# Transformer layer with HGRN recurrence, relative-bias attention and gated feed-forward stages

A Trainium2 kernel in raw Bass, and a series of changes to it. Each change is traced through the code, then its result is given.

The kernel streams twelve weight segments through a ring of `RING = 4` slots. Sync loads `raw`, ScalarE makes the high part, VectorE makes the low part, and TensorE multiplies both into the two halves of `gp`. Each of these engines walks the same segments and units `j`, and side work such as `hgrn`, `norms` and `attention` is hung on chosen units through `mid`, using the four banks of `mx`. Operands are also split into high and low parts, counted by `op_hi` and `op_ready`. All order between engines comes from semaphore counts, and VectorE orders its own dependent instructions through `own.link`.

## The inputs

The reference program's inputs, by name, type and shape:

~~~text
x: float32 [1, 256, 2048]
w_in: float32 [1, 2048, 11264]
b_gate: float32 [1, 4096]
norm_mix: float32 [1, 2048]
norm_ffn: float32 [1, 2048]
hgrn_lb_logits: float32 [2, 1024]
hgrn_out_gain: float32 [1, 1024]
q_gain: float32 [1, 128]
k_gain: float32 [1, 128]
rel_bias: float32 [1, 8, 191]
w_proj_a: float32 [1, 1024, 2048]
w_proj_b: float32 [1, 1024, 2048]
w_out: float32 [1, 2048, 2048]
w_ffn_in: float32 [1, 2048, 11264]
w_ffn_out: float32 [1, 5632, 2048]
a_norm_2: float32 [1, 2048]
a_w_in_2: float32 [1, 2048, 12288]
a_v_gain_2: float32 [1, 4096]
a_w_s_2: float32 [1, 8, 128, 128]
a_b_s_2: float32 [1, 8, 128]
a_w_out_2: float32 [1, 4096, 2048]
b_norm_2: float32 [0, 2048]
b_w_in_2: float32 [0, 2048, 8192]
b_w_mix_2: float32 [0, 8, 512, 512]
b_w_out_2: float32 [0, 4096, 2048]
c_norm_2: float32 [0, 2048]
c_w_in_2: float32 [0, 2048, 8192]
c_w_mix_2: float32 [0, 4, 1024, 1024]
c_scale_2: float32 [0, 4096]
c_w_out_2: float32 [0, 4096, 2048]
final_norm_2: float32 [2048]
~~~

## The kernel

This version passes the check below. Parts that the changes do not touch are left out, as marked.

~~~python
from contextlib import ExitStack
import concourse.bass as bass
from concourse import mybir
ALU = mybir.AluOpType
ACT = mybir.ActivationFunctionType
F32 = mybir.dt.float32
F32R = mybir.dt.float32r
AX_X = mybir.AxisListType.X
P = 128
T = 256
TB = T // P
D = 2048
DT = D // P
H = 8
DH = 128
DM = H * DH
CHUNK = 64
N_REL = 191
REL_FUTURE = CHUNK - 1
FF = 5632
FT = FF // P
E2 = 4096
ET = E2 // P
G = 8
EPS = 1e-6
NEG = -3.0e38
LN_MIN = 2.0 ** -64
NB = 512
UK = 2
RING = 4
LEVELS = 8
MASKED = 7
EXT = 384
class Segment:
    def __init__(self, weights, form, steps, rows, first, stride, operand):
        self.w, self.form, self.steps, self.units = weights, form, steps, rows // (UK * P)
        self.first, self.stride = first, stride
        self.operand = operand
        self.pair = 2 * self.units
        assert self.pair % RING == 0
class Chain:
    def __init__(self, eng, sem):
        self.eng, self.sem, self.base, self.step, self.at = eng, sem, 0, 0, 0
    def value(self):
        return self.at + self.base if not self.step else self.step[0] * self.step[1] + (self.base + self.at)
    def link(self, instruction):
        instruction.then_inc(self.sem, 1)
        self.at += 1
        self.eng.wait_ge(self.sem, self.value())
    def enter(self, i, per):
        self.base, self.at, self.step = self.base + self.at, 0, (i, per)
    def leave(self, steps):
        assert self.at == self.step[1], (self.at, self.step[1])
        self.base, self.at, self.step = self.base + steps * self.step[1], 0, 0
def build(nc, x, w_in, b_gate, norm_mix, norm_ffn, lb_logits, out_gain, q_gain, k_gain, rel_bias,
# ... lines 56 to 58 left out
    with ctx:
        top = [(nc.sbuf_base + 63) // 64 * 64]
        def at(name, shape, offset, dt=F32):
            return nc.alloc_sbuf_tensor_at(name, [P] + shape, dt, offset=offset)
        def size(shape):
            n = 4
            for s in shape:
                n *= s
            return n
        def new(name, shape, dt=F32):
            offset = top[0]
            top[0] += (size(shape) + 31) // 32 * 32
            return at(name, shape, offset, dt)
# ... lines 72 to 82 left out
        KB = 1024
# ... lines 84 to 147 left out
        gp = ctx.enter_context(nc.psum_tensor("gp", [P, 2, 2, NB], F32))
        mx = ctx.enter_context(nc.psum_tensor("mx", [P, 4, NB], F32))
        ext = nc.dram_tensor("ext", [H, EXT], F32, kind="Internal").ap()
        hankel = nc.dram_tensor("hankel", [H, P, T], F32, kind="Internal").ap()
        def sem(name):
            return ctx.enter_context(nc.semaphore(name))
# ... lines 154 to 194 left out
        v_ready = sem("v_ready")
        head_ready = sem("head_ready")
        pv_done = sem("pv_done")
        o_copied = sem("o_copied")
        sq_ready = sem("sq_ready")
        ms_done = sem("ms_done")
        factors_ready = sem("factors_ready")
        factors_spread = sem("factors_spread")
        factors_used = sem("factors_used")
        qk_normed = sem("qk_normed")
        norm_part = sem("norm_part")
        hank_in = sem("hank_in")
        s_done = sem("s_done")
        max_done = sem("max_done")
# ... lines 209 to 227 left out
        S = [
# ... lines 229 to 241 left out
        QF, IV, GQK, GATES, PROJ_A, PROJ_B, OUT, FFN_IN, FFN_OUT, V_IN, UG_IN, Y_OUT = range(len(S))
        unit0, block0 = [0], [0]
        for s in S:
            unit0.append(unit0[-1] + s.steps * s.pair)
            block0.append(block0[-1] + s.steps * 2)
        OPS = {QF: DT, PROJ_A: H, PROJ_B: H, OUT: DT, FFN_IN: DT, FFN_OUT: FT, V_IN: DT, Y_OUT: ET}
        op0, n = {}, 0
        for k in range(len(S)):
            op0[k] = n
            n += OPS.get(k, 0)
        def after(k, i, units):
            return i * S[k].pair + (unit0[k] + units)
        block = ctx.enter_context(nc.Block())
        @block.sync
        def _(sp):
            for b in range(TB):
                sp.dma_start(x_tok[:, b], x[b * P:(b + 1) * P, :]).then_inc(x_in[b], 16)
            def load(k, i):
                s = S[k]
                for j in range(s.pair):
# ... lines 262 to 265 left out
                    src = s.w[u * UK * P:(u + 1) * UK * P, bass.ds(i * s.stride + c, NB)]
                    sp.dma_start(raw[:, j % RING], src.rearrange("(k p) n -> p k n", p=P)).then_inc(
                        raw_in[j % RING], 16)
            load(0, 0)
            with sp.Fori(1, S[0].steps) as i:
                load(0, i)
            for k in range(1, len(S)):
                with sp.Fori(0, S[k].steps) as i:
                    load(k, i)
            sp.wait_ge(unit_used, unit0[Y_OUT])
            sp.dma_start(gain_fin[:], final_norm.partition_broadcast(P)).then_inc(gain_in, 16)
            for b in range(TB):
# ... lines 278 to 281 left out
        def _(pool):
# ... lines 283 to 316 left out
            def head_values(h, which):
                pool.wait_ge(pv_done, h + (H * which + 1))
                pool.tensor_copy(v_head[:], val[:, which, :, bass.ds(h * DH, DH)]).then_inc(v_ready, 1)
            pool.wait_ge(pre_ready, 2)
            weigh(0, 0)
# ... lines 322 to 345 left out
        def _(act):
            own = Chain(act, act_self)
            def split(slot, use, used):
                act.wait_ge(raw_in[slot], use)
                if used is not None:
                    act.wait_ge(unit_used, used)
                act.activation(w_hi[:, slot], raw[:, slot], ACT.Copy).then_inc(hi_ready, 1)
# ... lines 353 to 365 left out
            def run(k, evac, per=0, final=False, mid=None, begin=0, end=None):
                steps = (S[k].steps if end is None else end) - final
                if steps - begin == 1 and not final:
                    step(k, begin, evac, mid=mid)
                    return
                with act.Fori(begin, steps) as i:
                    own.enter(i - begin if begin else i, per)
                    step(k, i, evac, mid=mid)
                    own.leave(steps - begin)
                if final:
                    step(k, steps, evac, last=True)
            def none(i, b):
                pass
# ... lines 379 to 381 left out
            for which, r, src, n in rows:
                act.dma_start(vec_rows[r:r + n, which], src.rearrange("(r n) -> r n", n=P)).then_inc(vec_in, 16)
            act.dma_start(p_t[0:H, REL_FUTURE + 1:REL_FUTURE + 1 + N_REL], rel_bias).then_inc(rel_in, 16)
            act.wait_ge(ones_set, 1)
# ... lines 386 to 390 left out
            for c in range(2):
                for b in range(TB):
                    if c:
                        act.wait_ge(turned, 4)
                    act.activation(wide4[:, b * D // 2:(b + 1) * D // 2], x_tok[:, b, c * D // 2:(c + 1) * D // 2],
                                   ACT.Copy, scale=rx[:, b:b + 1]).then_inc(xn_ready, 1)
                for g in range(4 * c, 4 * c + 4):
                    for m in (2 * g, 2 * g + 1):
# ... lines 399 to 401 left out
                        act.activation(a_hi[:, m], mx[:, g % 4, (m % 2) * T:(m % 2 + 1) * T], ACT.Copy,
                                       scale=col(GAIN_MIX + m)).then_inc(op_hi, 1)
            for n in range(RING):
                split(n, 16, None)
            for g in range(8):
                act.wait_ge(turned, 9 + g)
                act.activation(x_t[:, 2 * g:2 * g + 2].rearrange("p m t -> p (m t)"), mx[:, g % 4], ACT.Copy).then_inc(
                    turned_out, 1)
            act.wait_ge(lb_max, 1)
            act.activation(lbw[:, 2:4], lbw[:, 2:4], ACT.Exp).then_inc(lb_exp, 1)
            def copy_out(dst):
                def evac(i, b):
                    act.activation(dst(i, b), gp[:, b], ACT.Copy).then_inc(bank_free[b], 1)
                return evac
            act.sem_inc(o_copied, 1)
            act.sem_inc(exp_done, 1)
            run(QF, copy_out(lambda i, b: qf[:, bass.ds(i * 8 + 4 * b, 4)].rearrange("p (a c) t -> p a (c t)", a=2)))
            def copied(k):
                for b in range(2):
                    act.wait_ge(bank_free[b], 1 + block0[k + 1] // 2)
            def decay_exp(h, buf):
                act.wait_ge(z_ready, h + 1)
                act.activation(decay[buf][:], decay[buf][:], ACT.Exp).then_inc(e_ready, 1)
            def hgrn_first(i, j):
                if j == 0:
                    copied(QF)
                    act.activation(wide[:], q_a, ACT.Sigmoid).then_inc(sig_ready, 1)
                if j == 1:
                    act.activation(f_a, f_a, ACT.Sigmoid).then_inc(sig_ready, 1)
# ... lines 431 to 438 left out
            def cross_copy(h):
                act.wait_ge(prod_done, h * 3 + 4)
                act.wait_ge(pv_done, h + 1)
                act.activation(p_t[:, P:2 * P], mx[:, 3, 0:P], ACT.Copy).then_inc(cross_copied, 1)
            def hgrn(i, j):
                h, u, b = i * 2 + j // 8, j % 8, j // 8
                if u == 2 and not (isinstance(i, int) and b == 1):
                    decay_exp(h + 1, 1 - b)
                if u == 4:
                    cross_copy(h)
                if u == 6:
                    act.wait_ge(pv_done, h + 2)
                    act.activation(q_a[:, bass.ds(h, 1)].rearrange("p a t -> p (a t)"), mx[:, 3, T:2 * T], ACT.Copy).then_inc(o_copied, 1)
            run(GQK, copy_out(lambda i, b: g_a[:, bass.ds(i, 1), 4 * b:4 * b + 4].rearrange("p a (b c) t -> p (a b) (c t)", c=2)), mid=hgrn)
            def rms(dst, src, dim):
                act.activation(dst, src, ACT.Sqrt, scale=1.0 / dim, bias=eps_c[0:dst.shape[0]]).then_inc(rstd_ready, 1)
            def gate_out(i, b):
                for m in range(4):
                    ins = act.activation(gates[:, bass.ds(i * 8 + (4 * b + m), 1)].rearrange("p a t -> p (a t)"),
                                         gp[:, b, m // 2, (m % 2) * T:(m % 2 + 1) * T], ACT.Sigmoid,
                                         bias=vec[:, 0, bass.ds(i * 8 + (B_GATE + 4 * b + m), 1)])
                ins.then_inc(bank_free[b], 1)
            def squares(r):
                if r:
                    act.wait_ge(ms_done, r)
                act.activation(wide[:], (q_a, q_b, k_b)[r], ACT.Square).then_inc(sq_ready, 1)
            def hgrn_end(i, j):
                hgrn(i + 3, j)
                if j == 15:
                    copied(GQK)
                    act.wait_ge(o_copied, H + 1)
                    squares(0)
            def norms(i, j):
                if j in (4, 9):
                    squares(j // 4)
                for r in range(3):
                    if j == 5 * r + 2:
                        act.wait_ge(ms_done, r + 1)
                        rms(part[0:H], mx[0:H, 2, 0:T], DH)
                if j == 3:
                    act.activation(keys[:], g_a[:, 0], ACT.Sigmoid).then_inc(sig_ready, 1)
                if j == 8:
                    act.wait_ge(y_f32, 1)
                    act.activation(ya_hi[:], q_a, ACT.Copy).then_inc(op_hi, H)
            def attention(i, j):
                h, u = (i - 2) * 4 + j // 4, j % 4
                if u == 0:
                    act.wait_ge(max_done, h + 1)
                    act.activation(p_n[:, 0:P], mx[:, 0, 0:P], ACT.Exp, bias=mneg[:, 0:1], accum_out=psum_[:, 0:1])
                    act.activation(p_n[:, P:3 * P], mx[:, 0, P:3 * P], ACT.Exp, bias=mneg[:, 1:2],
                                   accum_out=psum_[:, 1:2]).then_inc(exp_done, 1)
                if u == 2:
                    act.wait_ge(pt_done, h + 1)
                    act.activation(p_t[:], mx[:, 1, 0:3 * P], ACT.Copy).then_inc(pt_copied, 1)
                if u == 3:
                    act.wait_ge(pv_done, h + (H + 2))
                    act.activation(g_a[:, 1, bass.ds(h, 1)].rearrange("p a t -> p (a t)"), mx[:, 3, T:2 * T], ACT.Copy).then_inc(o_copied, 1)
            run(GATES, gate_out, mid=hgrn_end, end=1)
            run(GATES, gate_out, mid=norms, begin=1, end=2)
            run(GATES, gate_out, mid=attention, begin=2)
            act.wait_ge(unit_used, unit0[PROJ_A])
            act.wait_ge(o_copied, 2 * H + 1)
            for c in range(2):
                act.activation(a_hi[:, 4 * c:4 * c + 4], q_b[:, 4 * c:4 * c + 4], ACT.Copy).then_inc(op_hi, 4)
            run(PROJ_A, none)
            def merged(i, b):
                act.wait_ge(evac_v, i * 2 + (b + 1))
                act.activation(m_hi[:, bass.ds(i * 8 + 4 * b, 4)], gates[:, bass.ds(i * 8 + 4 * b, 4)], ACT.Copy).then_inc(op_hi, 4)
            run(PROJ_B, merged)
            def residual(r, gain):
                def evac(i, b):
                    act.wait_ge(evac_v, i * 2 + (5 + 4 * r + b))
                    for m in range(4):
                        ins = act.activation(a_hi[:, bass.ds(i * 8 + (4 * b + m), 1)], x_t[:, bass.ds(i * 8 + (4 * b + m), 1)],
                                             ACT.Copy, scale=vec[:, 0, bass.ds(i * 8 + (gain + 4 * b + m), 1)])
                    ins.then_inc(op_hi, 4)
                    act.activation(wide[:, 0:4], x_t[:, bass.ds(i * 8 + 4 * b, 4)], ACT.Square).then_inc(sq_ready, 1)
                return evac
            def norm_root(i, j):
                if j == 2:
                    act.wait_ge(ms_done, 4)
                    rms(rstd[:, 0], mx[:, 2, 0:T], D)
            run(OUT, residual(0, GAIN_FFN))
            def ffn(i, b):
                if b == 0:
                    act.wait_ge(bank_free[0], i + (block0[FFN_IN] // 2 + 2))
                    act.activation(wide[:, 0:4], wide[:, 0:4], ACT.Silu).then_inc(gated, 1)
                else:
                    act.wait_ge(y_f32, i + 2)
                    act.activation(ff_hi[:, bass.ds(i * 4, 4)], wide[:, 4:8], ACT.Copy).then_inc(op_hi, 4)
            run(FFN_IN, ffn, mid=norm_root, end=1)
            run(FFN_IN, ffn, begin=1)
            run(FFN_OUT, residual(1, GAIN_A))
            def v_first(i, j):
                if j == 2:
                    act.wait_ge(ms_done, 6)
                    rms(rstd[:, 0], mx[:, 2, 0:T], D)
                    rms(r_tok, mx[:, 3, 0:TB], D)
                if j == 6:
                    act.wait_ge(scale_ready, 1)
# ... lines 539 to 553 left out
            def ug(i, b):
                if b == 0:
                    act.wait_ge(bank_free[0], i + (block0[UG_IN] // 2 + 2))
                    act.activation(u_act[:], u_act[:], ACT.Gelu_apprx_tanh).then_inc(gated, 1)
                else:
                    act.wait_ge(bank_free[1], i + (block0[UG_IN] // 2 + 2))
                    act.activation(g_act[:], g_act[:], ACT.Silu).then_inc(gated, 1)
                    act.wait_ge(y_f32, i + (2 + S[FFN_IN].steps))
                    act.activation(y_hi[:, bass.ds(i * 4, 4)], y_one[:], ACT.Copy).then_inc(op_hi, 4)
            run(UG_IN, ug)
            def x_turned(i, j):
                g = j - 1
                if 0 <= g < 8:
                    act.wait_ge(fin_turned, g + 1)
                    b, c = g // 4, g % 4
                    act.activation(x_fin[:, b, c * NB:(c + 1) * NB], mx[:, g % 4], ACT.Copy).then_inc(fin_copied, 1)
            def fin(i, b):
                for t in range(TB):
                    if t == 0:
                        act.wait_ge(evac_v, i * 2 + (13 + b))
                    own.link(act.activation(wide4[:, 0:NB], x_fin[:, t, bass.ds(i * 2 * NB + b * NB, NB)], ACT.Square,
                                            accum_out=ssf[:, t, bass.ds(i * 2 + b, 1)]))
# ... lines 576 to 580 left out
        def _(dve):
            own = Chain(dve, dve_self)
            def split(slot, n):
                dve.wait_ge(hi_ready, n)
                dve.tensor_tensor(w_lo[:, slot], raw[:, slot], w_hi[:, slot], ALU.subtract).then_inc(lo_ready, 1)
            def step(k, i, evac, last=False, mid=None):
                s = S[k]
                for j in range(s.pair):
# ... lines 589 to 594 left out
                    if mid is not None:
                        mid(i, j)
            def run(k, evac, per=0, final=False, mid=None, begin=0, end=None):
                steps = (S[k].steps if end is None else end) - final
                if steps - begin == 1 and not final:
                    step(k, begin, evac, mid=mid)
                    return
                with dve.Fori(begin, steps) as i:
                    own.enter(i - begin if begin else i, per)
                    step(k, i, evac, mid=mid)
                    own.leave(steps - begin)
                if final:
                    step(k, steps, evac, last=True)
            def none(i, b):
                pass
            dve.memset(small[:, 0:1], EPS)
            dve.memset(gp[:, 0, 0, 0:1], 0.0).then_inc(bank_free[0], 1)
            dve.memset(gp[:, 1, 0, 0:1], 0.0).then_inc(bank_free[1], 1)
            dve.memset(ones[:], 1.0).then_inc(ones_set, 1)
            own.link(dve.memset(total[:], 0.0))
            dve.memset(total[:, H - 1:H], 1.0)
            dve.wait_ge(rel_in, 16)
            dve.tensor_copy(ext_sb[:, 0:REL_FUTURE + 1], ext_sb[:, REL_FUTURE + 1:REL_FUTURE + 2].broadcast_to([H, REL_FUTURE + 1]))
            e = REL_FUTURE + 1 + N_REL
            dve.tensor_copy(ext_sb[:, e:EXT], ext_sb[:, e - 1:e].broadcast_to([H, EXT - e])).then_inc(ext_made, 1)
            dve.wait_ge(vec_t, 1)
            own.link(dve.tensor_copy(vec[:, 0, 0:ROWS0], mx[:, 0, 0:ROWS0]))
            own.link(dve.tensor_copy(vec[:, 1, 0:ROWS1], mx[:, 1, 0:ROWS1]))
            dve.tensor_scalar(gq_c, vec[:, 1, Q_GAIN:Q_GAIN + 1], DH ** -0.5, None, ALU.mult).then_inc(vec_ready, 1)
            for g in range(8):
                for m in (2 * g, 2 * g + 1):
                    dve.wait_ge(op_hi, 2 * g + 2)
                    dve.scalar_tensor_tensor(out=a_lo[:, m], in0=mx[:, g % 4, (m % 2) * T:(m % 2 + 1) * T],
                                             scalar=col(GAIN_MIX + m), in1=a_hi[:, m].bitcast(F32), op0=ALU.mult,
# ... lines 629 to 643 left out
            def decays(h, buf, part_):
                out_ = decay[buf]
                if part_ == 0:
                    sums_within(h)
                for l in range(4 * part_, 4 * part_ + 4 - part_):
                    w = 1 << l
                    b4 = scan[:].rearrange("p (b h j) -> p b h j", h=2, j=w)
                    z4 = out_[:, l].rearrange("p (b h j) -> p b h j", h=2, j=w)
                    ref = b4[:, :, 0, w - 1:w].broadcast_to([P, T // (2 * w), w])
                    if w < CHUNK:
                        dve.tensor_tensor(z4[:, :, 1, :], b4[:, :, 1, :], ref, ALU.subtract)
                    else:
                        dve.tensor_copy(z4[:, :, 1, :], b4[:, :, 1, :])
                    dve.tensor_tensor(z4[:, :, 0, :], ref, b4[:, :, 0, :], ALU.subtract)
                if part_ == 1:
                    z, c1, c2, c3 = out_[:, LEVELS - 1], CHUNK, 2 * CHUNK, 3 * CHUNK
                    dve.tensor_scalar(z[:, c1:c2], scan[:, c1:c2], scan[:, c2 - 1:c2], -1.0, ALU.subtract, ALU.mult)
                    dve.tensor_copy(z[:, c2:c3], scan[:, c2:c3])
                    dve.tensor_scalar(z[:, c3:T], scan[:, c3:T], scan[:, c3 - 1:c3], None, ALU.add)
                    own.link(dve.tensor_scalar(z[:, 0:c1], scan[:, 0:c1], scan[:, c1 - 1:c1], -1.0, ALU.subtract, ALU.mult))
                    dve.tensor_scalar(z[:, 0:c1], z[:, 0:c1], scan[:, c2 - 1:c2], None, ALU.add).then_inc(z_ready, 1)
            def sums_within(h):
                lf = f_a[:, bass.ds(h, 1)].rearrange("p a t -> p (a t)")
                for c in range(T // CHUNK):
                    c0, c1 = c * CHUNK, (c + 1) * CHUNK
                    ins = dve.tensor_tensor_scan(scan[:, c0:c1], ones[:, 0:CHUNK], lf[:, c0:c1], 0.0, ALU.mult, ALU.add)
                own.link(ins)
            def scores(h, b):
                dve.wait_ge(prod_done, h * 3 + (b + 2))
                dve.wait_ge(pv_done, h + 1)
                part8 = mx[:, 0:2].rearrange("p a n -> p (a n)")
                own.link(dve.tensor_tensor(masked[:].rearrange("p l t -> p (l t)"), part8[:, 0:MASKED * P],
                                           masks[:].rearrange("p l t -> p (l t)"), ALU.mult))
                dst = p_t[:, 2 * b * P:(2 * b + 1) * P]
                own.link(dve.tensor_reduce(dst, masked[:].rearrange("p l t -> p t l"), AX_X, ALU.add))
                dve.tensor_tensor(dst[0:CHUNK, CHUNK:P], dst[0:CHUNK, CHUNK:P],
                                  part8[0:CHUNK, MASKED * P:MASKED * P + CHUNK], ALU.add).then_inc(p_ready, 1)
            def hgrn_first(i, j):
# ... lines 682 to 690 left out
                if j == 5:
                    dve.tensor_tensor(q_a, q_a, wide[:], ALU.mult).then_inc(pre_ready, 1)
                    dve.wait_ge(consts, 2 + MASKED)
                    dve.wait_ge(ln_ready, 1)
# ... lines 695 to 699 left out
            def hgrn(i, j):
                h, u, b = i * 2 + j // 8, j % 8, j // 8
                if u in (0, 1) and not (isinstance(i, int) and b == 1):
                    if u == 0:
                        dve.wait_ge(prod_done, h * 3 + 1)
                    decays(h + 1, 1 - b, u)
                if u in (2, 4):
                    scores(h, u // 2 - 1)
            run(GQK, none, per=12, mid=hgrn)
            def hgrn_end(i, j):
                hgrn(i + 3, j)
            def norms(i, j):
                flat = lambda a: a.rearrange("p h t -> p (h t)")
                for r, src in enumerate((q_a, q_b, k_b)):
                    if j == 5 * r + 3:
                        dve.wait_ge(rstd_ready, r + 1)
                        dve.reciprocal(part[0:H], part[0:H]).then_inc(factors_ready, 1)
                    if j == 5 * r + 5:
                        dve.wait_ge(factors_spread, r + 1)
                        factors = mx[:].rearrange("p a (c t) -> p (a c) t", c=2)
                        if r == 0:
                            for h in range(H):
                                ins = dve.scalar_tensor_tensor(out=src[:, h], in0=src[:, h], scalar=vec[:, 1, OUT_GAIN + h:OUT_GAIN + h + 1],
                                                               in1=factors[:, h], op0=ALU.mult, op1=ALU.mult)
                        else:
                            gain = gq_c if r == 1 else vec[:, 1, K_GAIN:K_GAIN + 1]
                            ins = dve.scalar_tensor_tensor(out=flat(src), in0=flat(src), scalar=gain,
                                                           in1=mx[:].rearrange("p a n -> p (a n)"), op0=ALU.mult, op1=ALU.mult)
                        ins.then_inc(factors_used if r < 2 else qk_normed, 1)
                if j == 6:
                    dve.wait_ge(sig_ready, 3)
                    own.link(dve.tensor_tensor(keys[:], keys[:], g_a[:, 0], ALU.mult))
                if j == 7:
                    dve.wait_ge(factors_used, 1)
                    dve.tensor_tensor(q_a, q_a, keys[:], ALU.mult).then_inc(y_f32, 1)
                if j == 9:
                    dve.wait_ge(op_hi, op0[PROJ_A] + H)
                    dve.tensor_tensor(ya_lo[:], q_a, ya_hi[:].bitcast(F32), ALU.subtract).then_inc(op_ready, H)
            def attention(i, j):
                h, u = (i - 2) * 4 + j // 4, j % 4
                if u == 0:
                    dve.wait_ge(s_done, h + 2)
                    s3 = mx[:, 0, 0:3 * P]
                    hidden = mx[0:CHUNK, 0, 0:3 * P].rearrange("p (a n) -> p a n", n=P)[:, 0:3:2, CHUNK:P]
                    own.link(dve.memset(hidden, NEG))
                    dve.tensor_reduce(mpos[:, 0:1], s3[:, 0:P], AX_X, ALU.max)
                    own.link(dve.tensor_reduce(mpos[:, 1:2], s3[:, P:3 * P], AX_X, ALU.max))
                    dve.tensor_scalar(mneg, mpos, -1.0, None, ALU.mult).then_inc(max_done, 1)
                if u == 1:
                    dve.wait_ge(exp_done, h + 2)
                    own.link(dve.reciprocal(rsum, psum_))
                    dve.tensor_scalar(p_n[:, 0:P], p_n[:, 0:P], rsum[:, 0:1], None, ALU.mult)
                    dve.tensor_scalar(p_n[:, P:3 * P], p_n[:, P:3 * P], rsum[:, 1:2], None, ALU.mult).then_inc(pn_ready, 1)
            run(GATES, none, mid=hgrn_end, end=1)
            run(GATES, none, mid=norms, begin=1, end=2)
            run(GATES, none, per=12, mid=attention, begin=2)
            for c in range(2):
                dve.wait_ge(op_hi, op0[PROJ_B] + 4 * c + 4)
                dve.tensor_tensor(a_lo[:, 4 * c:4 * c + 4], q_b[:, 4 * c:4 * c + 4], a_hi[:, 4 * c:4 * c + 4].bitcast(F32),
                                  ALU.subtract).then_inc(op_ready, 4)
            def proj_a(i, b):
                g4 = gates[:, bass.ds(i * 8 + 4 * b, 4)].rearrange("p (a c) t -> p a (c t)", a=2)
                dve.tensor_tensor(g4, gp[:, b], g4, ALU.mult).then_inc(bank_free[b], 1)
            def proj_b(i, b):
                ga = gates[:, bass.ds(i * 8 + 4 * b, 4)].rearrange("p (a c) t -> p a (c t)", a=2)
# ... lines 765 to 768 left out
                dve.sem_inc(evac_v, 1)
                dve.wait_ge(op_hi, i * 8 + (op0[OUT] + 4 * b + 4))
                four = bass.ds(i * 8 + 4 * b, 4)
                dve.tensor_tensor(m_lo[:, four], gates[:, four], m_hi[:, four].bitcast(F32), ALU.subtract).then_inc(op_ready, 4)
            run(PROJ_A, proj_a)
            run(PROJ_B, proj_b, per=4)
            def residual(r, gain, k):
                def evac(i, b):
                    x4 = x_t[:, bass.ds(i * 8 + 4 * b, 4)].rearrange("p (a c) t -> p a (c t)", a=2)
                    own.link(dve.tensor_tensor(x4, gp[:, b], x4, ALU.add))
                    dve.sem_inc(evac_v, 1)
                    dve.sem_inc(bank_free[b], 1)
                    dve.wait_ge(op_hi, i * 8 + (op0[k] + 4 * b + 4))
                    for m in range(4):
                        one = bass.ds(i * 8 + (4 * b + m), 1)
                        ins = dve.scalar_tensor_tensor(out=a_lo[:, one], in0=x_t[:, one],
                                                       scalar=vec[:, 0, bass.ds(i * 8 + (gain + 4 * b + m), 1)],
                                                       in1=a_hi[:, one].bitcast(F32), op0=ALU.mult, op1=ALU.subtract)
                    ins.then_inc(op_ready, 4)
                    dve.wait_ge(sq_ready, i * 2 + (4 + 4 * r + b))
                    own.link(dve.tensor_reduce(part[:], wide[:, 0:4].rearrange("p m t -> p t m"), AX_X, ALU.add))
                    own.link(dve.tensor_tensor(total[:], total[:], part[:], ALU.add))
                return evac
            def scaled(dst, b):
                dve.tensor_tensor(dst, gp[:, b].rearrange("p a (c t) -> p (a c) t", c=2), rstd[:].broadcast_to([P, 4, T]),
                                  ALU.mult).then_inc(bank_free[b], 1)
            own.link(dve.memset(total[:], 0.0))
            run(OUT, residual(0, GAIN_FFN, FFN_IN), per=6)
            dve.sem_inc(norm_part, 1)
            def norm_inverse(i, j):
                if j == 2:
                    dve.wait_ge(rstd_ready, 4)
                    own.link(dve.reciprocal(rstd[:], rstd[:]))
            def ffn(i, b):
                if b == 0:
                    scaled(wide[:, 0:4], 0)
                    return
                scaled(wide[:, 4:8], 1)
                dve.wait_ge(bank_free[1], i + (block0[FFN_IN] // 2 + 2))
                dve.wait_ge(gated, i + 1)
                own.link(dve.tensor_tensor(wide[:, 4:8], wide[:, 4:8], wide[:, 0:4], ALU.mult))
                dve.sem_inc(y_f32, 1)
                dve.wait_ge(op_hi, i * 4 + (op0[FFN_OUT] + 4))
                dve.tensor_tensor(ff_lo[:, bass.ds(i * 4, 4)], wide[:, 4:8], ff_hi[:, bass.ds(i * 4, 4)].bitcast(F32),
                                  ALU.subtract).then_inc(op_ready, 4)
            run(FFN_IN, ffn, mid=norm_inverse, end=1)
            run(FFN_IN, ffn, per=1, begin=1)
            own.link(dve.memset(total[:], 0.0))
            run(FFN_OUT, residual(1, GAIN_A, V_IN), per=6)
            dve.sem_inc(norm_part, 1)
            def v_first(i, j):
                if j == 2:
                    dve.wait_ge(rstd_ready, 6)
                    own.link(dve.reciprocal(rstd[:], rstd[:]))
                    dve.reciprocal(r_tok, r_tok).then_inc(scale_ready, 1)
            run(V_IN, none, mid=v_first, end=1)
            run(V_IN, none, begin=1)
            dve.wait_ge(sums, 1)
            own.link(dve.tensor_reduce(tot, ssv, AX_X, ALU.add))
            dve.sem_inc(sums2, 1)
            dve.wait_ge(rstd_ready, 7)
            own.link(dve.reciprocal(rv, rv))
            dve.wait_ge(ws_turned, 1)
# ... lines 832 to 834 left out
                                        mx[:, 0:2].rearrange("p a n -> p (a n)"), rv[:, t:t + 1], None, ALU.mult)
            ins.then_inc(ws_ready, 1)
            def ug(i, b):
                if b == 0:
                    scaled(u_act[:], 0)
                    dve.wait_ge(sv_done, i + 2)
                    dve.wait_ge(op_hi, i * 4 + op0[Y_OUT])
                    for c in range(4):
                        ins = dve.scalar_tensor_tensor(
                            out=y_one[:, c].rearrange("p (b t) -> p b t", b=TB),
                            in0=mx[:, c // 2, (c % 2) * T:(c % 2 + 1) * T].rearrange("p (b t) -> p b t", b=TB),
                            scalar=vec[:, 0, bass.ds(i * 4 + (V_GAIN + c), 1)],
                            in1=bs_all[:, bass.ds(i, 1)].broadcast_to([P, TB, P]), op0=ALU.mult, op1=ALU.add)
                    own.link(ins)
                    dve.sem_inc(sv_used, 1)
                    dve.wait_ge(gated, i * 2 + (S[FFN_IN].steps + 1))
                    own.link(dve.tensor_tensor(y_one[:], y_one[:], u_act[:], ALU.mult))
                else:
                    scaled(g_act[:], 1)
                    dve.wait_ge(gated, i * 2 + (S[FFN_IN].steps + 2))
                    own.link(dve.tensor_tensor(y_one[:], y_one[:], g_act[:], ALU.mult))
                    dve.sem_inc(y_f32, 1)
                    dve.wait_ge(op_hi, i * 4 + (op0[Y_OUT] + 4))
                    dve.tensor_tensor(y_lo[:, bass.ds(i * 4, 4)], y_one[:], y_hi[:, bass.ds(i * 4, 4)].bitcast(F32),
                                      ALU.subtract).then_inc(op_ready, 4)
            run(UG_IN, ug, per=3)
            def fin(i, b):
                if not isinstance(i, int) and b == 0:
                    dve.wait_ge(fin_copied, 8)
                xf = x_fin[:, :, bass.ds(i * 2 * NB + b * NB, NB)]
                own.link(dve.tensor_tensor(xf, gp[:, b], xf, ALU.add))
                dve.sem_inc(evac_v, 1)
                dve.sem_inc(bank_free[b], 1)
# ... lines 868 to 870 left out
            dve.sem_inc(sums2, 1)
            dve.wait_ge(rstd_ready, 8)
            own.link(dve.reciprocal(rf, rf))
            dve.wait_ge(gain_in, 16)
            for b in range(TB):
                dve.scalar_tensor_tensor(out=x_fin[:, b], in0=x_fin[:, b], scalar=rf[:, b:b + 1], in1=gain_fin[:],
                                         op0=ALU.mult, op1=ALU.mult).then_inc(out_ready, 1)
        @block.tensor
        def _(pe):
# ... lines 880 to 911 left out
            def run(k, mid=None, begin=0, end=None):
                end = S[k].steps if end is None else end
                if end - begin == 1:
                    step(k, begin, mid)
                    return
                with pe.Fori(begin, end) as i:
                    step(k, i, mid)
            pe.wait_ge(consts, 2)
            pe.wait_ge(vec_in, 16 * 9)
            pe.transpose(mx[:, 0, 0:ROWS0], vec_rows[0:ROWS0, 0], ident[0:ROWS0, 0:ROWS0])
            pe.transpose(mx[:, 1, 0:ROWS1], vec_rows[0:ROWS1, 1], ident[0:ROWS1, 0:ROWS1]).then_inc(vec_t, 1)
            pe.wait_ge(vec_ready, 1)
            for g in range(8):
# ... lines 925 to 946 left out
            def level_products(h, b, buf):
                tb = slice(b * P, (b + 1) * P)
                if b == 0:
                    pe.wait_ge(qk_ready, h + 1)
                pe.wait_ge(p_ready, h * 2 + (b + 1))
                part8 = mx[:, 0:2].rearrange("p a n -> p (a n)")
                pe.matmul(part8[:, 0:P], key_head[buf][:, tb], q_a[:, bass.ds(h, 1), tb].rearrange("p a t -> p (a t)"),
                          start=True, stop=True, skip_group_check=True)
                for l in range(MASKED - 1):
                    pe.matmul(part8[:, (l + 1) * P:(l + 2) * P], decay[buf][:, l, tb], decay[buf][:, l, tb],
                              start=True, stop=True, skip_group_check=True)
                c0 = b * P
                pe.matmul(part8[0:CHUNK, MASKED * P:MASKED * P + CHUNK], decay[buf][:, LEVELS - 2, c0:c0 + CHUNK],
                          decay[buf][:, LEVELS - 2, c0 + CHUNK:c0 + P], start=True, stop=True,
                          skip_group_check=True).then_inc(prod_done, 1)
            def values(h):
                pe.wait_ge(v_ready, h + 1)
                pe.wait_ge(o_copied, h + 1)
                pe.matmul(mx[:, 3, T:2 * T], v_head[:, 0], p_t[:, 0:T], start=True, stop=False, skip_group_check=True)
                pe.matmul(mx[:, 3, T + P:2 * T], v_head[:, 1], p_t[:, T:3 * P], start=False, stop=True,
                          skip_group_check=True).then_inc(pv_done, 1)
            def hgrn(i, j):
                h, u, b = i * 2 + j // 8, j % 8, j // 8
                if u == 1:
                    level_products(h, 0, b)
                if u == 3:
                    level_products(h, 1, b)
                    pe.wait_ge(o_copied, h + 1)
                    pe.matmul(mx[:, 3, 0:P], decay[b][:, LEVELS - 1, 0:P], decay[b][:, LEVELS - 1, P:T], start=True,
                              stop=True, skip_group_check=True).then_inc(prod_done, 1)
                if u == 6:
                    pe.wait_ge(p_ready, h * 2 + 3)
                    pe.wait_ge(cross_copied, h + 1)
                    values(h)
            run(GQK, mid=hgrn)
            def hgrn_end(i, j):
                hgrn(i + 3, j)
            def norms(i, j):
                for r in range(3):
                    if j == 5 * r + 1:
                        pe.wait_ge(sq_ready, r + 1)
                        if r:
                            pe.wait_ge(factors_used, r)
                        for h in range(H):
                            ins = pe.matmul(mx[0:H, 2, 0:T], total[:, H - 1 - h:2 * H - 1 - h], wide[:, h], start=h == 0,
                                            stop=h == H - 1, skip_group_check=True)
                        ins.then_inc(ms_done, 1)
                    if j == 5 * r + 4:
                        pe.wait_ge(factors_ready, r + 1)
                        for h in range(H):
                            ins = pe.matmul(mx[:, h // 2, (h % 2) * T:(h % 2 + 1) * T], ident[0:H, h:h + 1].broadcast_to([H, P]),
                                            part[0:H], start=h % 2 == 0, stop=h % 2 == 1, skip_group_check=True)
                        ins.then_inc(factors_spread, 1)
            def attention(i, j):
                h, u = (i - 2) * 4 + j // 4, j % 4
                if u == 0:
                    if j == 0:
                        pe.wait_ge(qk_normed, 1)
                    pe.wait_ge(hank_in, h * 16 + 16)
                    pe.wait_ge(head_ready, h + (H + 1))
                    pe.wait_ge(exp_done, h + 1)
                    kh = g_a[:, 2, bass.ds(h, 1)].rearrange("p a t -> p (a t)")
                    s_ = mx[:, 0]
                    pe.matmul(s_[:, 0:P], hank[:, 0:P], flip[:], start=True, stop=False, skip_group_check=True)
                    pe.matmul(s_[:, P:2 * P], hank[:, P:T], flip[:], start=False, stop=False, skip_group_check=True)
                    pe.matmul(s_[:, 2 * P:3 * P], hank[:, 0:P], flip[:], start=False, stop=False, skip_group_check=True)
                    pe.matmul(s_[:, 0:P], q_head[:, 0:P], kh[:, 0:P], start=False, stop=True, skip_group_check=True)
                    pe.matmul(s_[:, P:3 * P], q_head[:, P:T], kh, start=False, stop=True,
                              skip_group_check=True).then_inc(s_done, 1)
                if u == 2:
                    pe.wait_ge(pn_ready, h + 1)
                    for c in range(3):
                        ins = pe.transpose(mx[:, 1, c * P:(c + 1) * P], p_n[:, c * P:(c + 1) * P], ident[:])
                    ins.then_inc(pt_done, 1)
                if u == 3:
                    pe.wait_ge(pt_copied, h + 1)
                    values(h + H)
# ... lines 1024 to 1029 left out
            def norm_sum(r):
                pe.wait_ge(norm_part, r + 1)
                pe.matmul(mx[:, 2, 0:T], ones[:], total[:], start=True, stop=True, skip_group_check=True).then_inc(ms_done, 1)
            def norm_ffn_sum(i, j):
                if j == 1:
                    norm_sum(0)
# ... lines 1036 to 1038 left out
            def v_first(i, j):
                if j == 1:
                    norm_sum(1)
                    for t in range(TB):
                        ins = pe.matmul(mx[:, 3, t:t + 1], total[:, t * P:(t + 1) * P], ones[:, 0:1], start=True,
                                        stop=True, skip_group_check=True)
                    ins.then_inc(ms_done, 1)
                if j == 6:
                    pe.wait_ge(ws_in, 16)
# ... lines 1048 to 1080 left out
def kernel(**inputs):
# ... lines 1082 to 1086 left out
    def given(name):
        a = np.ascontiguousarray(inputs[name])
        arrays[name + "_in"] = a
        return nc.dram_tensor(name + "_in", a.shape, F32, kind="ExternalInput").ap()
    one = lambda name: given(name)[0]
    out = nc.dram_tensor("result", [1, T, D], F32, kind="ExternalOutput").ap()
# ... lines 1093 to 1100 left out
~~~

## The check

Each version is built for the chip and then run in the instruction-level simulator with its race detector on. The run must end, and the outputs must be finite and agree with the reference within bounds. A version can fail by a data race (a PSUM bank conflict among them), a semaphore race, a deadlock, NaN or inf, wrong values, a read of memory that it has not written, or a refusal by the build. The simulator fills memory that was never written with NaN and refuses most reads of bytes that still belong to an earlier tile.

## Change 1, to the kernel above

~~~diff
--- before.py
+++ after.py
@@ -198,8 +198,6 @@
         o_copied = sem("o_copied")
         sq_ready = sem("sq_ready")
         ms_done = sem("ms_done")
-        factors_ready = sem("factors_ready")
-        factors_spread = sem("factors_spread")
         factors_used = sem("factors_used")
         qk_normed = sem("qk_normed")
         norm_part = sem("norm_part")
@@ -451,30 +449,26 @@
                     act.activation(q_a[:, bass.ds(h, 1)].rearrange("p a t -> p (a t)"), mx[:, 3, T:2 * T], ACT.Copy).then_inc(o_copied, 1)
             run(GQK, copy_out(lambda i, b: g_a[:, bass.ds(i, 1), 4 * b:4 * b + 4].rearrange("p a (b c) t -> p (a b) (c t)", c=2)), mid=hgrn)
             def rms(dst, src, dim):
-                act.activation(dst, src, ACT.Sqrt, scale=1.0 / dim, bias=eps_c[0:dst.shape[0]]).then_inc(rstd_ready, 1)
+                act.activation(dst, src, ACT.Sqrt, scale=1.0 / dim, bias=eps_c).then_inc(rstd_ready, 1)
             def gate_out(i, b):
                 for m in range(4):
                     ins = act.activation(gates[:, bass.ds(i * 8 + (4 * b + m), 1)].rearrange("p a t -> p (a t)"),
                                          gp[:, b, m // 2, (m % 2) * T:(m % 2 + 1) * T], ACT.Sigmoid,
                                          bias=vec[:, 0, bass.ds(i * 8 + (B_GATE + 4 * b + m), 1)])
                 ins.then_inc(bank_free[b], 1)
-            def squares(r):
-                if r:
-                    act.wait_ge(ms_done, r)
-                act.activation(wide[:], (q_a, q_b, k_b)[r], ACT.Square).then_inc(sq_ready, 1)
             def hgrn_end(i, j):
                 hgrn(i + 3, j)
-                if j == 15:
-                    copied(GQK)
-                    act.wait_ge(o_copied, H + 1)
-                    squares(0)
             def norms(i, j):
-                if j in (4, 9):
-                    squares(j // 4)
-                for r in range(3):
+                for r, src in enumerate((q_a, q_b, k_b)):
+                    if j == 5 * r:
+                        copied(GQK)
+                        act.wait_ge(o_copied, H + 1)
+                        if r:
+                            act.wait_ge(factors_used, r)
+                        act.activation(wide[:], src, ACT.Square).then_inc(sq_ready, 1)
                     if j == 5 * r + 2:
                         act.wait_ge(ms_done, r + 1)
-                        rms(part[0:H], mx[0:H, 2, 0:T], DH)
+                        rms(wide4, mx[:].rearrange("p a n -> p (a n)"), DH)
                 if j == 3:
                     act.activation(keys[:], g_a[:, 0], ACT.Sigmoid).then_inc(sig_ready, 1)
                 if j == 8:
@@ -611,8 +605,6 @@
             dve.memset(gp[:, 0, 0, 0:1], 0.0).then_inc(bank_free[0], 1)
             dve.memset(gp[:, 1, 0, 0:1], 0.0).then_inc(bank_free[1], 1)
             dve.memset(ones[:], 1.0).then_inc(ones_set, 1)
-            own.link(dve.memset(total[:], 0.0))
-            dve.memset(total[:, H - 1:H], 1.0)
             dve.wait_ge(rel_in, 16)
             dve.tensor_copy(ext_sb[:, 0:REL_FUTURE + 1], ext_sb[:, REL_FUTURE + 1:REL_FUTURE + 2].broadcast_to([H, REL_FUTURE + 1]))
             e = REL_FUTURE + 1 + N_REL
@@ -711,21 +703,21 @@
             def norms(i, j):
                 flat = lambda a: a.rearrange("p h t -> p (h t)")
                 for r, src in enumerate((q_a, q_b, k_b)):
-                    if j == 5 * r + 3:
+                    two = j - (5 * r + 2)
+                    if 0 <= two < 4:
                         dve.wait_ge(rstd_ready, r + 1)
-                        dve.reciprocal(part[0:H], part[0:H]).then_inc(factors_ready, 1)
-                    if j == 5 * r + 5:
-                        dve.wait_ge(factors_spread, r + 1)
-                        factors = mx[:].rearrange("p a (c t) -> p (a c) t", c=2)
+                        heads = slice(2 * two, 2 * two + 2)
+                        own.link(dve.reciprocal(wide[:, heads], wide[:, heads]))
                         if r == 0:
-                            for h in range(H):
+                            for h in (2 * two, 2 * two + 1):
                                 ins = dve.scalar_tensor_tensor(out=src[:, h], in0=src[:, h], scalar=vec[:, 1, OUT_GAIN + h:OUT_GAIN + h + 1],
-                                                               in1=factors[:, h], op0=ALU.mult, op1=ALU.mult)
+                                                               in1=wide[:, h], op0=ALU.mult, op1=ALU.mult)
                         else:
                             gain = gq_c if r == 1 else vec[:, 1, K_GAIN:K_GAIN + 1]
-                            ins = dve.scalar_tensor_tensor(out=flat(src), in0=flat(src), scalar=gain,
-                                                           in1=mx[:].rearrange("p a n -> p (a n)"), op0=ALU.mult, op1=ALU.mult)
-                        ins.then_inc(factors_used if r < 2 else qk_normed, 1)
+                            ins = dve.scalar_tensor_tensor(out=flat(src[:, heads]), in0=flat(src[:, heads]), scalar=gain,
+                                                           in1=flat(wide[:, heads]), op0=ALU.mult, op1=ALU.mult)
+                        if two == 3:
+                            ins.then_inc(factors_used if r < 2 else qk_normed, 1)
                 if j == 6:
                     dve.wait_ge(sig_ready, 3)
                     own.link(dve.tensor_tensor(keys[:], keys[:], g_a[:, 0], ALU.mult))
@@ -985,18 +977,11 @@
                 for r in range(3):
                     if j == 5 * r + 1:
                         pe.wait_ge(sq_ready, r + 1)
-                        if r:
-                            pe.wait_ge(factors_used, r)
-                        for h in range(H):
-                            ins = pe.matmul(mx[0:H, 2, 0:T], total[:, H - 1 - h:2 * H - 1 - h], wide[:, h], start=h == 0,
-                                            stop=h == H - 1, skip_group_check=True)
+                        pe.wait_ge(o_copied, H + 1)
+                        for b in range(4):
+                            ins = pe.matmul(mx[:, b], ones[:], wide4[:, b * NB:(b + 1) * NB], start=True, stop=True,
+                                            skip_group_check=True)
                         ins.then_inc(ms_done, 1)
-                    if j == 5 * r + 4:
-                        pe.wait_ge(factors_ready, r + 1)
-                        for h in range(H):
-                            ins = pe.matmul(mx[:, h // 2, (h % 2) * T:(h % 2 + 1) * T], ident[0:H, h:h + 1].broadcast_to([H, P]),
-                                            part[0:H], start=h % 2 == 0, stop=h % 2 == 1, skip_group_check=True)
-                        ins.then_inc(factors_spread, 1)
             def attention(i, j):
                 h, u = (i - 2) * 4 + j // 4, j % 4
                 if u == 0:
~~~

In `norms`, this change sums squares per head with `ones` matmuls across all partitions, takes roots into `wide4`, inverts and applies them there in head pairs, and drops `factors_ready`, `factors_spread` and the first `total` memsets. Two things are to be checked: whether `factors_used` holds each later Square into `wide` until the last factor is read, and whether nothing reads `total` before its remaining memset.

ScalarE's Square for `r` stands at `j == 5 * r`, behind `act.wait_ge(factors_used, r)` for `r` of 1 and 2. VectorE takes four head pairs at `j` from 5r+2 to 5r+5 and posts `factors_used` only under `if two == 3:`, on the last product. VectorE's queue is strict FIFO, as the Trainium skill's page on PSUM states, so this post follows the reads of all eight heads. Within a round, the root overwrites `wide4` after `ms_done` r+1, when TensorE has read the squares. `rstd_ready` r+1 then releases the reciprocals, and each is linked before its product. The first sums overwrite `mx` after `o_copied` 9, and those of each later round after a `sq_ready` that ScalarE posts behind its own root. The first place holds.

TensorE's `norms` now reads `ones` and `wide4` only. The printed readers of `total` that remain are `residual`, `norm_sum` and `v_first`. `own.link(dve.memset(total[:], 0.0))` stands before `run(OUT, residual(0, GAIN_FFN, FFN_IN), per=6)`, and both sums wait for `norm_part`, posted after the additions. `norms` still posts `sq_ready`, `ms_done` and `rstd_ready` three times each, so the later waits for 4 fit. Nothing waits on the two dropped semaphores.

Verdict: it passes the check.

Result: the version passed the check.

## Change 2, on top of change 1

~~~diff
--- before.py
+++ after.py
@@ -517,9 +517,6 @@
                 if b == 0:
                     act.wait_ge(bank_free[0], i + (block0[FFN_IN] // 2 + 2))
                     act.activation(wide[:, 0:4], wide[:, 0:4], ACT.Silu).then_inc(gated, 1)
-                else:
-                    act.wait_ge(y_f32, i + 2)
-                    act.activation(ff_hi[:, bass.ds(i * 4, 4)], wide[:, 4:8], ACT.Copy).then_inc(op_hi, 4)
             run(FFN_IN, ffn, mid=norm_root, end=1)
             run(FFN_IN, ffn, begin=1)
             run(FFN_OUT, residual(1, GAIN_A))
@@ -552,8 +549,6 @@
                 else:
                     act.wait_ge(bank_free[1], i + (block0[UG_IN] // 2 + 2))
                     act.activation(g_act[:], g_act[:], ACT.Silu).then_inc(gated, 1)
-                    act.wait_ge(y_f32, i + (2 + S[FFN_IN].steps))
-                    act.activation(y_hi[:, bass.ds(i * 4, 4)], y_one[:], ACT.Copy).then_inc(op_hi, 4)
             run(UG_IN, ug)
             def x_turned(i, j):
                 g = j - 1
@@ -605,6 +600,8 @@
             dve.memset(gp[:, 0, 0, 0:1], 0.0).then_inc(bank_free[0], 1)
             dve.memset(gp[:, 1, 0, 0:1], 0.0).then_inc(bank_free[1], 1)
             dve.memset(ones[:], 1.0).then_inc(ones_set, 1)
+            own.link(dve.memset(total[:], 0.0))
+            dve.memset(total[:, H - 1:H], 1.0)
             dve.wait_ge(rel_in, 16)
             dve.tensor_copy(ext_sb[:, 0:REL_FUTURE + 1], ext_sb[:, REL_FUTURE + 1:REL_FUTURE + 2].broadcast_to([H, REL_FUTURE + 1]))
             e = REL_FUTURE + 1 + N_REL
~~~

This change removes the ScalarE copies into `ff_hi` and `y_hi`, with their `y_f32` waits and `op_hi` increments, and restores the two early memsets of `total`. Two things are to be checked: whether every `op_hi` value that VectorE's `ffn` and `ug` wait for is still reached, and whether `ff_hi` and `y_hi` are written before the subtractions read them.

From `OPS`, `op0[FFN_OUT]` is 16 + 8 + 8 + 16 + 16 = 64. Before `FFN_IN` ScalarE posts `op_hi` 16 times for `a_hi` in the first mix, `H` = 8 for `ya_hi`, 8 for the next `a_hi`, 16 in `merged` and 16 in `residual(0, GAIN_FFN)`, which makes 64. VectorE's first `ffn` with `b` of 1 waits for `i * 4 + (op0[FFN_OUT] + 4)` = 68. ScalarE's `ffn` now posts only `gated`, so the count stays at 64.

ScalarE's next `op_hi` post is in `residual(1, GAIN_A)`, behind `evac_v` 9. VectorE posts that value in its own `residual(1, GAIN_A, V_IN)`, after the `ffn` where it stands. VectorE therefore makes no further `split` and posts no `lo_ready`. TensorE runs out of low weights, `unit_used` stops, and ScalarE's `split` stops as well.

For the second place, no copy into `ff_hi` or `y_hi` is left, so the subtractions would read bytes that hold no high parts. That fault comes later, because the wait stands in front of the subtraction. The early memsets of `total` do no harm. All engines stop for good.

Verdict: it deadlocks.

Result: the version deadlocked.

~~~text
DeadlockException: Deadlock detected!
simulate(): machine quiescent with 40 timeline(s) still parked — deadlock:
  core 0 I-11294: parked on DeviceAcquire { device: Engine { engine: PE, component: WAIT_STAGE }, role: OTHER, parts: DeviceParts { mask: 65535, mode: 0 } }
  core 0 I-11294: parked on SemWait { wait: SyncWait { sync_type: semaphore, id: 105, ant_name: Some("lo_ready"), wait_mode: sem_ge_reg, wait_value: None, wait_reg: Some("PE_tmp_11291") }, receive_overhead_ns: 29 }
  core 0 I-11295: parked on DeviceAcquire { device: Engine { engine: PE, component: WAIT_STAGE }, role: OTHER, parts: DeviceParts { mask: 65535, mode: 0 } }
  core 0 I-11296: parked on DeviceAcquire { device: Engine { engine: PE, component: WAIT_STAGE }, role: OTHER, parts: DeviceParts { mask: 65535, mode: 0 } }
[cut]
~~~

## Change 3, on top of change 1

~~~diff
--- before.py
+++ after.py
@@ -243,10 +243,12 @@
             unit0.append(unit0[-1] + s.steps * s.pair)
             block0.append(block0[-1] + s.steps * 2)
         OPS = {QF: DT, PROJ_A: H, PROJ_B: H, OUT: DT, FFN_IN: DT, FFN_OUT: FT, V_IN: DT, Y_OUT: ET}
-        op0, n = {}, 0
+        ALONE = (FFN_OUT, Y_OUT)
+        op0, hi0, n, n_hi = {}, {}, 0, 0
         for k in range(len(S)):
-            op0[k] = n
+            op0[k], hi0[k] = n, n_hi
             n += OPS.get(k, 0)
+            n_hi += 0 if k in ALONE else OPS.get(k, 0)
         def after(k, i, units):
             return i * S[k].pair + (unit0[k] + units)
         block = ctx.enter_context(nc.Block())
@@ -442,14 +444,14 @@
                 h, u, b = i * 2 + j // 8, j % 8, j // 8
                 if u == 2 and not (isinstance(i, int) and b == 1):
                     decay_exp(h + 1, 1 - b)
-                if u == 4:
+                if u == 5:
                     cross_copy(h)
-                if u == 6:
+                if u == 7:
                     act.wait_ge(pv_done, h + 2)
                     act.activation(q_a[:, bass.ds(h, 1)].rearrange("p a t -> p (a t)"), mx[:, 3, T:2 * T], ACT.Copy).then_inc(o_copied, 1)
             run(GQK, copy_out(lambda i, b: g_a[:, bass.ds(i, 1), 4 * b:4 * b + 4].rearrange("p a (b c) t -> p (a b) (c t)", c=2)), mid=hgrn)
             def rms(dst, src, dim):
-                act.activation(dst, src, ACT.Sqrt, scale=1.0 / dim, bias=eps_c).then_inc(rstd_ready, 1)
+                act.activation(dst, src, ACT.Sqrt, scale=1.0 / dim, bias=eps_c[0:dst.shape[0]]).then_inc(rstd_ready, 1)
             def gate_out(i, b):
                 for m in range(4):
                     ins = act.activation(gates[:, bass.ds(i * 8 + (4 * b + m), 1)].rearrange("p a t -> p (a t)"),
@@ -770,7 +772,7 @@
                     own.link(dve.tensor_tensor(x4, gp[:, b], x4, ALU.add))
                     dve.sem_inc(evac_v, 1)
                     dve.sem_inc(bank_free[b], 1)
-                    dve.wait_ge(op_hi, i * 8 + (op0[k] + 4 * b + 4))
+                    dve.wait_ge(op_hi, i * 8 + (hi0[k] + 4 * b + 4))
                     for m in range(4):
                         one = bass.ds(i * 8 + (4 * b + m), 1)
                         ins = dve.scalar_tensor_tensor(out=a_lo[:, one], in0=x_t[:, one],
@@ -799,12 +801,11 @@
                 dve.wait_ge(bank_free[1], i + (block0[FFN_IN] // 2 + 2))
                 dve.wait_ge(gated, i + 1)
                 own.link(dve.tensor_tensor(wide[:, 4:8], wide[:, 4:8], wide[:, 0:4], ALU.mult))
-                dve.sem_inc(y_f32, 1)
-                dve.wait_ge(op_hi, i * 4 + (op0[FFN_OUT] + 4))
+                own.link(dve.tensor_copy(ff_hi[:, bass.ds(i * 4, 4)], wide[:, 4:8]))
                 dve.tensor_tensor(ff_lo[:, bass.ds(i * 4, 4)], wide[:, 4:8], ff_hi[:, bass.ds(i * 4, 4)].bitcast(F32),
                                   ALU.subtract).then_inc(op_ready, 4)
             run(FFN_IN, ffn, mid=norm_inverse, end=1)
-            run(FFN_IN, ffn, per=1, begin=1)
+            run(FFN_IN, ffn, per=2, begin=1)
             own.link(dve.memset(total[:], 0.0))
             run(FFN_OUT, residual(1, GAIN_A, V_IN), per=6)
             dve.sem_inc(norm_part, 1)
@@ -830,7 +831,6 @@
                 if b == 0:
                     scaled(u_act[:], 0)
                     dve.wait_ge(sv_done, i + 2)
-                    dve.wait_ge(op_hi, i * 4 + op0[Y_OUT])
                     for c in range(4):
                         ins = dve.scalar_tensor_tensor(
                             out=y_one[:, c].rearrange("p (b t) -> p b t", b=TB),
@@ -845,11 +845,10 @@
                     scaled(g_act[:], 1)
                     dve.wait_ge(gated, i * 2 + (S[FFN_IN].steps + 2))
                     own.link(dve.tensor_tensor(y_one[:], y_one[:], g_act[:], ALU.mult))
-                    dve.sem_inc(y_f32, 1)
-                    dve.wait_ge(op_hi, i * 4 + (op0[Y_OUT] + 4))
+                    own.link(dve.tensor_copy(y_hi[:, bass.ds(i * 4, 4)], y_one[:]))
                     dve.tensor_tensor(y_lo[:, bass.ds(i * 4, 4)], y_one[:], y_hi[:, bass.ds(i * 4, 4)].bitcast(F32),
                                       ALU.subtract).then_inc(op_ready, 4)
-            run(UG_IN, ug, per=3)
+            run(UG_IN, ug, per=4)
             def fin(i, b):
                 if not isinstance(i, int) and b == 0:
                     dve.wait_ge(fin_copied, 8)
~~~

This change has VectorE write `ff_hi` and `y_hi`, drops its `y_f32` increments there, counts `op_hi` through `hi0` in `residual`, and moves ScalarE's `cross_copy` and output copy in `hgrn` one step later. Two things are to be checked: whether the `hi0` counts match the `op_hi` increments actually made, and whether every `y_f32` value that ScalarE's `ffn` and `ug` wait for is posted.

With `ALONE` left out of `n_hi`, `hi0[FFN_IN]` is 48, and `hi0[FFN_OUT]` and `hi0[V_IN]` are both 64. For `residual(0, GAIN_FFN, FFN_IN)` this equals the posts made. ScalarE's `ffn`, however, keeps `.then_inc(op_hi, 4)` in each of 5632 / 512 = 11 steps. The wait for 68 in `residual(1, GAIN_A, V_IN)` could thus be met by posts that do not belong to `a_hi`. This is a fault, but it lies in `FFN_OUT`, one segment further on.

The only printed `y_f32` post left is VectorE's in `norms` at `j == 7`, so the count is 1. ScalarE's `ffn` at `i` = 0 and `b` = 1 still has `act.wait_ge(y_f32, i + 2)`, which asks for 2. VectorE's `ffn` and `ug` no longer post it.

ScalarE therefore stands at this wait during the first step of `FFN_IN`. It makes no more `split`, so `hi_ready` stops. VectorE's `split` waits for `hi_ready` and posts no `lo_ready`, and TensorE waits for `lo_ready`. No engine holds a post that could raise `y_f32`, and the kernel deadlocks.

Verdict: it deadlocks.

Result: the version deadlocked.

~~~text
DeadlockException: Deadlock detected!
simulate(): machine quiescent with 41 timeline(s) still parked — deadlock:
  core 0 I-11316: parked on DeviceAcquire { device: Engine { engine: PE, component: WAIT_STAGE }, role: OTHER, parts: DeviceParts { mask: 65535, mode: 0 } }
  core 0 I-11316: parked on SemWait { wait: SyncWait { sync_type: semaphore, id: 105, ant_name: Some("lo_ready"), wait_mode: sem_ge_reg, wait_value: None, wait_reg: Some("PE_tmp_11313") }, receive_overhead_ns: 29 }
  core 0 I-11317: parked on DeviceAcquire { device: Engine { engine: PE, component: WAIT_STAGE }, role: OTHER, parts: DeviceParts { mask: 65535, mode: 0 } }
  core 0 I-11318: parked on DeviceAcquire { device: Engine { engine: PE, component: WAIT_STAGE }, role: OTHER, parts: DeviceParts { mask: 65535, mode: 0 } }
[cut]
~~~

## Change 4, to the kernel above

~~~diff
--- before.py
+++ after.py
@@ -558,8 +558,6 @@
                 else:
                     act.wait_ge(bank_free[1], i + (block0[UG_IN] // 2 + 2))
                     act.activation(g_act[:], g_act[:], ACT.Silu).then_inc(gated, 1)
-                    act.wait_ge(y_f32, i + (2 + S[FFN_IN].steps))
-                    act.activation(y_hi[:, bass.ds(i * 4, 4)], y_one[:], ACT.Copy).then_inc(op_hi, 4)
             run(UG_IN, ug)
             def x_turned(i, j):
                 g = j - 1
@@ -703,8 +701,8 @@
                     if u == 0:
                         dve.wait_ge(prod_done, h * 3 + 1)
                     decays(h + 1, 1 - b, u)
-                if u in (2, 4):
-                    scores(h, u // 2 - 1)
+                if u in (2, 5):
+                    scores(h, u // 5)
             run(GQK, none, per=12, mid=hgrn)
             def hgrn_end(i, j):
                 hgrn(i + 3, j)
~~~

This change removes ScalarE's copy of `y_one` into `y_hi` in `ug`, with its `y_f32` wait and `op_hi` increment, and moves VectorE's second `scores` call from `u == 4` to `u == 5`. Two things are to be checked: whether `p_ready` from the moved call can still arrive before TensorE's `values` needs it, and whether `op_hi` still reaches the counts that VectorE's `ug` waits for.

VectorE's `scores(h, u // 5)` yields block 0 at `u` = 2 and block 1 at `u` = 5. Block 1 waits for `prod_done` h*3+3, which TensorE posts at `u == 3`, and it posts `p_ready` one step before TensorE's `pe.wait_ge(p_ready, h * 2 + 3)` at `u == 6`. The links per step remain 12, matching `per=12`. The first place holds.

`op0[Y_OUT]` is 16 + 8 + 8 + 16 + 16 + 44 + 16 = 124. ScalarE's posts up to `residual(1, GAIN_A)` reach exactly 124, so VectorE's `ug` passes its wait at `i` = 0 and `b` = 0. With `b` of 1 it posts `y_f32` and waits for `op_hi` 124 + 4 = 128. The post of 4 stood on the removed copy, and no later printed ScalarE line posts `op_hi`.

VectorE stays there, so its `split` posts no more `lo_ready`. TensorE runs out of low weights, `unit_used` stops, and ScalarE's `split` stops behind it. The missing write of `y_hi` is a second fault, but the subtraction that reads it stands after the wait. The kernel deadlocks.

Verdict: it deadlocks.

Result: the version deadlocked.

~~~text
DeadlockException: Deadlock detected!
simulate(): machine quiescent with 40 timeline(s) still parked — deadlock:
  core 0 I-13516: parked on DeviceAcquire { device: Engine { engine: PE, component: WAIT_STAGE }, role: OTHER, parts: DeviceParts { mask: 65535, mode: 0 } }
  core 0 I-13516: parked on SemWait { wait: SyncWait { sync_type: semaphore, id: 105, ant_name: Some("lo_ready"), wait_mode: sem_ge_reg, wait_value: None, wait_reg: Some("PE_tmp_13513") }, receive_overhead_ns: 29 }
  core 0 I-13517: parked on DeviceAcquire { device: Engine { engine: PE, component: WAIT_STAGE }, role: OTHER, parts: DeviceParts { mask: 65535, mode: 0 } }
  core 0 I-13518: parked on DeviceAcquire { device: Engine { engine: PE, component: WAIT_STAGE }, role: OTHER, parts: DeviceParts { mask: 65535, mode: 0 } }
[cut]
~~~

## Change 5, to the kernel above

~~~diff
--- before.py
+++ after.py
@@ -969,12 +969,12 @@
                 h, u, b = i * 2 + j // 8, j % 8, j // 8
                 if u == 1:
                     level_products(h, 0, b)
-                if u == 3:
+                if u == 4:
                     level_products(h, 1, b)
                     pe.wait_ge(o_copied, h + 1)
                     pe.matmul(mx[:, 3, 0:P], decay[b][:, LEVELS - 1, 0:P], decay[b][:, LEVELS - 1, P:T], start=True,
                               stop=True, skip_group_check=True).then_inc(prod_done, 1)
-                if u == 6:
+                if u == 7:
                     pe.wait_ge(p_ready, h * 2 + 3)
                     pe.wait_ge(cross_copied, h + 1)
                     values(h)
~~~

This change moves TensorE's second `level_products` call and the matmul after it from `u == 3` to `u == 4`, and `values` from `u == 6` to `u == 7`. Two things are to be checked: whether TensorE can post `pv_done` at `u == 7` while ScalarE waits for it at `u == 6`, and whether `prod_done` can reach `scores` and `cross_copy`, both still at `u == 4`.

ScalarE runs `split(n, 16, None)` for each `n` of `range(RING)` before the first segment and so enters the steps four units ahead. Unit 7's high part exists when ScalarE waits for `pv_done` at `u == 6`. VectorE's `hgrn` acts at `u` of 0, 1, 2 and 4, so nothing there holds its low part back. TensorE's `values(h)` at `u == 7` needs `p_ready` h*2+3 from `scores` at `u` 4, `cross_copied` h+1 from ScalarE at `u` 4, and `o_copied` h+1 from the previous head. GpSimd's `v_ready` needs `pv_done` h+1, also the previous head's. None depends on the copy where ScalarE waits, so `pv_done` arrives.

Head `h` posts `prod_done` once at `u == 1` and twice at `u == 4`, giving h*3+3 for `scores` and h*3+4 for `cross_copy`. Before these, TensorE waits for `p_ready` h*2+2 from VectorE's `u` 2 and for the previous head's `o_copied`. In VectorE's `step`, `mid(i, j)` closes the loop body. The next head's products wait for `p_ready` h*2+3, so `mx` is read before it is overwritten. VectorE's `decays(h + 1, 1 - b, u)` still follows its wait for `prod_done` h*3+1, so the previous head's matmuls have read that `decay` buffer.

Verdict: it passes the check.

Result: the version passed the check.
